# A change to a kernel

A Trainium2 kernel in raw Bass. Each change is traced through the code before it is run; then its result is given, and at the end why.

## The inputs

From the reference program:

~~~python
D_MODEL = 1024
BATCH = 1
SEQ = 256
DEPTH = 2
N_A = DEPTH // 2
N_B = DEPTH - N_A
GLA_HEADS = 4
GLA_QK = D_MODEL // 2
GLA_V = D_MODEL
GLA_HEAD_K = GLA_QK // GLA_HEADS
GLA_HEAD_V = GLA_V // GLA_HEADS
GATE_RANK = 16
GATE_TAU = 16.0
GLA_CHUNK = 64
GLA_IN = 2 * GLA_QK + 2 * GLA_V + GATE_RANK
SB_HEADS = 16
SB_HEAD_DIM = D_MODEL // SB_HEADS
BLOCK_Q = 128
D_FF = 4 * D_MODEL
DEEPNORM_ALPHA = (2.0 * DEPTH) ** 0.25
DEEPNORM_BETA = (8.0 * DEPTH) ** -0.25
LN_EPS = 1e-5
RMS_EPS = 1e-6
HEAD_DIM = 64
N_FOX_HEADS = D_MODEL // (2 * HEAD_DIM)
N_RET_HEADS = D_MODEL // (2 * HEAD_DIM)
FOX_WIDTH = N_FOX_HEADS * HEAD_DIM
RET_WIDTH = N_RET_HEADS * HEAD_DIM
MIX_WIDTH = FOX_WIDTH + RET_WIDTH
D_FF_2 = -(-8 * D_MODEL // (3 * 128)) * 128
CONV_WIDTH = 3
PLE_DIM = 256
Q_BLOCK = 128
RET_CHUNK = 128
ROPE_BASE = 10000.0
NORM_EPS = 1e-6
GN_EPS = 1e-5
IN_SIZES = (FOX_WIDTH, FOX_WIDTH, FOX_WIDTH, N_FOX_HEADS, RET_WIDTH, RET_WIDTH, RET_WIDTH, RET_WIDTH)
def setup_inputs(seed=0):
    out = dict(first_inputs(seed))
    for name, value in second_inputs(seed + 1).items():
        if name != "x":
            out[name + "_2"] = value
    return out
def setup_inputs(seed=0):
    import zlib
    import numpy as np
    out = dict(_drawn_inputs(seed))
    spreads = {}
    factors = {'gla_b_a': 4.48,
     'gla_norm_g': 8.0,
     'forget_bias_2': 25.52,
     'conv_b_2': 8.0,
     'ple_norm_w_2': 5.037}
    for name, (base, spread) in spreads.items():
        noise = np.random.default_rng([zlib.crc32(name.encode()), seed]).standard_normal(out[name].shape)
        drawn = base * np.exp(spread * noise) if base else spread * noise
        out[name] = __import__('jax').numpy.asarray(drawn.astype(out[name].dtype))
    for name, factor in factors.items():
        out[name] = (out[name] * factor).astype(out[name].dtype)
    return out
~~~

## The kernel

This version passes the check below. Parts that the changes do not touch are left out, as marked.

~~~python
import concourse.bass as bass
from concourse import mybir
from contextlib import ExitStack
import numpy as np
S = 256
D = 1024
NT = D // 128
FF = 4096
FF2 = 2816
DEPTH = 2
CW = 2048
N_UP = FF // 256
# ... lines 13 to 17 left out
GLA_H, SB_H, FOX_H, RET_H = 4, 16, 8, 8
# ... lines 19 to 27 left out
C_IN = [C_B2 + PER_B2 * n for n in range(DEPTH)]
# ... lines 29 to 33 left out
RAW, SPLIT = 6, 3
# ... lines 35 to 43 left out
def build_program(nc, xT, xtok, lnp, wstream, wa1, wa2, wf, fbias, pT, params, consts, decay, out):
# ... lines 45 to 47 left out
    with ctx:
        def sb(name, shape, dt=f32):
            return ctx.enter_context(nc.sbuf_tensor(name, shape, dt))
        def sem(name):
            return ctx.enter_context(nc.semaphore(name))
# ... lines 53 to 55 left out
        hT = sb("hT", [128, NT, S])
        xs = sb("xs", [128, NT, 2, S], f32r)
        xhi, xlo = xs[:, :, 0, :], xs[:, :, 1, :]
# ... lines 59 to 82 left out
        def par(name, i):
            return pv[:, PV[name] + i:PV[name] + i + 1]
        ident, blk, tri, neg = (const(n, 128) for n in ("ident", "blk", "tri", "neg"))
# ... lines 86 to 95 left out
        yf, sqf, qf, kf, gf, hf = (flat(t) for t in (y, sq, qT, kT, gT, hT))
# ... lines 97 to 106 left out
        acc = ctx.enter_context(nc.psum_tensor("acc", [128, NT, S], f32))
        ring = ctx.enter_context(nc.psum_tensor("ring", [128, 4, 512], f32))
        def bank(i):
            return ring[:, i, :]
        def acc_bank(i):
            return acc[:, 2 * i:2 * i + 2, :].rearrange("p t s -> p (t s)")
        def in_bank(j):
            return j if j < 4 else j % 2
        raw_in = [sem(f"raw_in{i}") for i in range(RAW)]
        hi_made, lo_made = sem("hi_made"), sem("lo_made")
        chunk_used = sem("chunk_used")
        gemm_free = sem("gemm_free")
        v_half = sem("v_half")
        const_in, wa1_in, par_in, dec_in, p_in = (sem(n) for n in ("const_in", "wa1_in", "par_in", "dec_in", "p_in"))
        x_in = [sem(f"x_in{q}") for q in range(4)]
        half_in, half_hi, half_lo = sem("half_in"), sem("half_hi"), sem("half_lo")
        zeros_made = sem("zeros_made")
        piece_in = [sem(f"piece_in{q}") for q in range(3)] + [raw_in[0]]
        piece_hi, piece_lo = sem("piece_hi"), sem("piece_lo")
        out_made, out_in = sem("out_made"), sem("out_in")
        acc_zero, acc_done, out_done = sem("acc_zero"), sem("acc_done"), sem("out_done")
        xh_made, x_made, h_made = sem("xh_made"), sem("x_made"), sem("h_made")
        y_made, mean_done, yc_made = sem("y_made"), sem("mean_done"), sem("yc_made")
        sq_made, var_done, rs_made = (sem(n) for n in ("sq_made", "var_done", "rs_made"))
        up_half, half_cross, half_sum, half_sq, half_hid = (sem("last_" + n) for n in ("up", "cross", "sum", "sq", "hi"))
        hid_cross, hid_sq, hid_hi, hid_lo = (sem(n) for n in ("hid_cross", "hid_sq", "hid_hi", "hid_lo"))
        a_cross, a_sum, g_cross, g_sum = (sem(n) for n in ("a_cross", "a_sum", "g_cross", "g_sum"))
        a_copied, conv_step, conv_made, gelu_made = (sem(n) for n in ("a_copied", "conv_step", "conv_made", "gelu_made"))
        prod_made, prod_hi, prod_lo = sem("prod_made"), sem("prod_hi"), sem("prod_lo")
        p_hi, p_lo, sig_made = sem("p_hi"), sem("p_lo"), sem("sig_made")
        wf_made, r_col_done, r_col_copied = sem("wf_made"), sem("r_col_done"), sem("r_col_copied")
        silu_made, sq_summed = sem("silu_made"), sem("sq_summed")
        z_scaled, gelu_scaled = sem("z_scaled"), sem("gelu_scaled")
        pick_made = sem("pick_made")
        proj_done = sem("proj_done")
# ... lines 142 to 147 stand in the diff
             "a1_done", "a1_copied", "gate_done", "ln", "cum", "exp", "kend", "dec", "attd", "attc", "attm",
             "ktd", "ktc", "ud", "st", "od", "sq", "var", "rs"))
        signs_made = sem("signs_made")
        s_z, s_abs, s_ln, s_sp, s_hi, s_L, s_lw, s_w, s_wm, s_o = (sem("sb_" + n) for n in ("z", "abs", "ln", "sp", "hi", "L", "lw", "w", "wm", "o"))
        wf_in = sem("wf_in")
        f_part, f_copied = sem("fox_part"), sem("fox_copied")
        f_log, f_logit, f_ln, f_cum, f_z, f_mx, f_e, f_p, f_td, f_tc, f_o = (
            sem("fox_" + n) for n in ("log", "logit", "lnf", "cum", "z", "mx", "e", "p", "td", "tc", "o"))
        r_swap, r_rdy, r_s, r_m, r_o, r_vs, r_vc, r_sq, r_var, r_rs = (
            sem("ret_" + n) for n in ("swap", "rdy", "s", "m", "o", "vs", "vc", "sq", "var", "rs"))
        def tok(t, half):
            return slice(t * D + half * 512, t * D + half * 512 + 512)
        def ln_bank(n, t, half):
            return acc_bank(2 * t + half) if n % 2 else bank(2 * t + half)
        def turn_bank(n, t, half):
            return bank(2 * t + half) if n % 2 else acc_bank(2 * t + half)
        def four(ap):
            return ap.rearrange("p (f s) -> p f s", f=4)
        def x_part(x, t, half):
            return x[:, 4 * half:4 * half + 4, t * 128:t * 128 + 128]
        def piece(q):
            return slice(q * 512, q * 512 + 512)
        def half(i):
            return slice(i * 1024, i * 1024 + 1024)
        def gains(n):
            return kf if n == 2 else sqf
        def sb_bank(h):
            return acc_bank(2 + h % 2) if h // 2 % 2 else bank(2 + h % 2)
        class Own:
            def __init__(self, eng, s):
                self.eng, self.s, self.n = eng, s, 0
            def mark(self, ins):
                self.n += 1
                ins.then_inc(self.s, 1)
# ... lines 182 to 184 left out
            def sync(self, ins):
                self.need(self.mark(ins))
# ... lines 187 to 210 left out
        def split_hi(act, c, m=0, per=RAW):
# ... lines 212 to 216 left out
            act.copy(whi[:, c % SPLIT, :], raw[:, c % RAW, :]).then_inc(hi_made, 1)
        def split_lo(dve, c, m=0, per=RAW):
# ... lines 219 to 223 left out
            dve.tensor_tensor(wlo[:, c % SPLIT, :], raw[:, c % RAW, :], whi[:, c % SPLIT, :].bitcast(f32),
                              ALU.subtract).then_inc(lo_made, 1)
        @block.tensor
        def _(pe):
# ... lines 228 to 231 left out
            def gemm(c, b, x_need=None, m=0, between=None):
# ... lines 233 to 235 left out
                if x_need is not None:
                    for k in range(NT):
                        if k % 2 == 0:
                            pe.wait_ge(x_made, 4 * x_need + k // 2 + 1)
# ... lines 240 to 252 left out
            def rows_wide(c, b, second, ts=(0, 1), X=None, before_second_bank=None):
                wh, wl = whi[:, c % SPLIT, :], wlo[:, c % SPLIT, :]
                pe.wait_ge(lo_made, c + 1)
                for t in ts:
                    at = slice(t * 128, t * 128 + 128)
                    in_two = X is not None and t == 1 and second == 0
                    if X is not None:
                        pe.wait_ge(*((first_lo, 2) if in_two else (x_made, 4 * X + 2 * t + second + 1)))
                    if t and before_second_bank is not None:
                        pe.wait_ge(gemm_free, before_second_bank)
                    for i in range(4):
                        if in_two and i == 2:
                            pe.wait_ge(x_made, 4 * X + 3)
# ... lines 266 to 281 left out
            def first_gemm():
# ... lines 283 to 285 left out
                for q in range(4):
                    pe.wait_ge(*((piece_lo, q + 1) if q < 3 else (lo_made, 1)))
                    pe.wait_ge(x_made, q + 1)
                    for k in (2 * q, 2 * q + 1):
                        for t in range(2):
                            w = slice(k * 256 + t * 128, k * 256 + t * 128 + 128)
                            mm = three(bank(0)[:, t * 256:t * 256 + 256], whi[:, 0, w], wlo[:, 0, w], xhi[:, k, :],
                                       xlo[:, k, :], k == 0 and t == 0, k == NT - 1, skip_group_check=True)
                mm.then_inc(chunk_used, 1)
            def wide_gemm(c, b, x_need=None, mc=0, between=None, by_halves=False):
                pe.wait_ge(lo_made, mc + (c + 1))
                wh, wl = whi[:, c % SPLIT, :], wlo[:, c % SPLIT, :]
                order = ([(k, t) for k in range(NT) for t in range(2)] if x_need is not None else
                         [(k, t) for t in range(2) for k in range(NT)])
                for k, t in order:
                    if x_need is not None and k % 2 == 0 and t == 0:
                        pe.wait_ge(x_made, 4 * x_need + k // 2 + 1)
# ... lines 303 to 305 left out
                    pe.matmul(bank(b + t)[:, 0:256], wl[:, w], xhi[:, k, :], start=k == 0, stop=False,
                              skip_group_check=True)
                    mm = pe.matmul(bank(b + t), wh[:, w], xs[:, k, :, :].rearrange("p a s -> p (a s)"), start=False,
                                   stop=k == NT - 1, skip_group_check=True)
                    if by_halves and k == NT - 1 and t == 0:
                        mm.then_inc(up_half, 1)
                mm.then_inc(chunk_used, 1)
            def wide_half(c, X, t):
                at = slice(t * 128, t * 128 + 128)
# ... lines 315 to 317 left out
                for k in range(NT):
                    if t == 1 and k == 0:
                        pe.wait_ge(first_lo, {2: 1, 5: 3}[X])
                    elif k % 4 == (2 if t == 1 and k < 4 else 0):
                        pe.wait_ge(x_made, 4 * X + 2 * t + k // 4 + 1)
                    for f in range(2):
                        w, o = slice(k * 256 + f * 128, k * 256 + f * 128 + 128), two(bank(f))
                        pe.matmul(o[:, 0, at], wl[:, w], xhi[:, k, at], start=t == 0 and k == 0, stop=False,
                                  skip_group_check=True)
                        mm = pe.matmul(o[:, :, at], wh[:, w], xs[:, k, :, at], start=False, stop=k == NT - 1,
# ... lines 328 to 340 stand in the diff
                        mm = three(two(acc_bank(1))[:, f, at], wh[:, w], wl[:, w], xhi[:, k, at], xlo[:, k, at],
                                   t == 0 and k == 0 and f == 0, k == NT - 1, skip_group_check=True)
                if t == 1:
                    mm.then_inc(chunk_used, 1)
            def rows_half(n, c, t, half, l1, l2, first, last, ks=range(2)):
                o, wh, wl = ln_bank(n, t, half), whi[:, c % SPLIT, :], wlo[:, c % SPLIT, :]
                for k in range(2):
                    w = slice(k * D + half * 512, k * D + half * 512 + 512)
                    at = slice(t * 128, t * 128 + 128)
                    pe.matmul(o, l1[:, k, at], wh[:, w], start=first and k == 0, stop=False, skip_group_check=True)
                    pe.matmul(o, l1[:, k, at], wl[:, w], start=False, stop=False, skip_group_check=True)
                    mm = pe.matmul(o, l2[:, k, at], wh[:, w], start=False, stop=last and k == 1, skip_group_check=True)
                return mm
            def busy(o, n):
                for _ in range(n):
                    pe.matmul(o, ident, cosT, start=True, stop=True, skip_group_check=True)
            def turn(n, t, src):
                for half in range(2):
                    in_two = n < 3 and t == 1 and half == 0
                    pe.wait_ge(*((first_h, n + 1) if in_two else (ln_h, 4 * n + 2 * t + half + 1)))
                    for f in range(4):
                        if in_two and f == 2:
                            mm.then_inc(first_T, 1)
                            pe.wait_ge(ln_h, 4 * n + 2 * t + half + 1)
                        at = t * D + half * 512 + f * 128
                        to = acc_bank(1) if in_two and f >= 2 else turn_bank(n, t, half)
                        mm = pe.transpose(to[:, f * 128:f * 128 + 128], src[:, at:at + 128], ident)
                    mm.then_inc(ln_T, 1)
            def last_two(n, a, b, src, early):
                (ca, *xa), (cb, *xb) = a, b
                for half in range(2):
                    rows_half(n, ca, 0, half, *xa, False, False)
                yield
                for half in range(2):
                    rows_half(n, cb, 0, half, *xb, False, True).then_inc(ln_acc, 1)
                for half in range(2):
# ... lines 377 to 379 left out
                turn(n, 0, src)
# ... lines 381 to 383 left out
                turn(n, 1, src)
            def rows_end(n, c0, X, early):
                def x_of(j):
                    return xhi[:, 2 * j:2 * j + 2, :], xlo[:, 2 * j:2 * j + 2, :]
                pe.wait_ge(lo_made, c0 + 3)
                pe.wait_ge(x_made, 4 * X + 3)
# ... lines 390 to 392 left out
                pe.wait_ge(x_made, 4 * X + 4)
                for _ in end:
                    pass
            def rows_product(n, c0, X, before_second, early):
                for j in range(2):
                    pe.wait_ge(lo_made, c0 + j + 1)
                    pe.wait_ge(x_made, 4 * X + j + 1)
                    for t in range(2):
                        if j == 0 and t == 1:
                            before_second()
                        for half in range(2):
                            mm = rows_half(n, c0 + j, t, half, xhi[:, 2 * j:2 * j + 2, :], xlo[:, 2 * j:2 * j + 2, :],
# ... lines 405 to 421 left out
            def ple_projection(c, L):
                pe.wait_ge(lo_made, c + 1)
                pe.wait_ge(p_lo, L + 1)
                for j in range(4):
                    pe.wait_ge(y_made, 4 * (2 + 3 * L) + j + 1)
# ... lines 427 to 432 left out
            def product_by_rows(c0, X, before_high, after_first):
                for j in range(4):
                    c = c0 + j
                    pe.wait_ge(lo_made, c + 1)
                    pe.wait_ge(x_made, 4 * X + j + 1)
# ... lines 438 to 469 left out
            def mlp(n, x_need, last_src, early):
                c0, free, h0, m1 = C_MLP[n], FREE[f"mlp{n}"], N_UP * n, 2 * n + 1
                def hid(i):
                    return hhi[:, i % 3, :, :], hlo[:, i % 3, :, :]
                def step(i, m=0):
                    cu = c0 + 2 * i - 1
                    if i > 1:
                        pe.wait_ge(gemm_free, m * 6 + (free + i - 1))
                    wide_gemm(cu, 2 * (i % 2), mc=m * 12, by_halves=i == N_UP - 1)
                    if i == N_UP - 1:
                        return
                    pe.wait_ge(hid_lo, m * 6 + (h0 + i))
                    pe.wait_ge(lo_made, m * 12 + (cu + 2))
                    for t in range(2):
                        for half in range(2):
                            mm = rows_half(m1, cu + 1, t, half, *hid(i - 1), i == 1, False)
                    mm.then_inc(chunk_used, 1)
                wide_half(c0, x_need, 1)
                for i in range(1, 3):
                    step(i)
                with pe.Fori(0, (N_UP - 4) // 6) as m:
                    for i in range(3, 9):
                        step(i, m)
                step(N_UP - 1)
                pe.wait_ge(hid_lo, h0 + N_UP - 1)
                pe.wait_ge(lo_made, c0 + 2 * N_UP - 1)
                end = last_two(m1, (c0 + 2 * N_UP - 2, *hid(N_UP - 2)), (c0 + 2 * N_UP - 1, *hid(N_UP - 1)), last_src, early)
                next(end)
                pe.wait_ge(hid_lo, h0 + N_UP)
                pe.wait_ge(lo_made, c0 + 2 * N_UP)
                for _ in end:
                    pass
# ... lines 502 to 625 left out
            def sb_first_rows():
                rows_wide(C_SB_IN, 0, 0, (0,), 3)
                pe.wait_ge(x_made, 4 * 3 + 2)
# ... lines 629 to 638 left out
            def sb_sums(h):
                b = sb_bank(h)
                high, low = (sp_part(t, h) for t in (hhi, hlo))
# ... lines 642 to 649 left out
            def sb_values(p):
                if p >= 4:
                    pe.wait_ge(x_made, 4 * 4 + p // 2 - 1)
# ... lines 653 to 664 left out
            def out_rows(j, t):
                if t == 0:
                    pe.wait_ge(lo_made, C_SB_O + j + 1)
                    pe.wait_ge(x_made, 4 * 4 + j + 1)
                for half in range(2):
                    mm = rows_half(2, C_SB_O + j, t, half, xhi[:, 2 * j:2 * j + 2, :], xlo[:, 2 * j:2 * j + 2, :], j == 0, False)
# ... lines 671 to 681 left out
            sb_values(5)
            pe.wait_ge(s_w, 14)
            out_rows(0, 1)
            sb_values(6)
            sb_sums(14)
            sb_sums(15)
# ... lines 688 to 694 stand in the diff
                    if L == 0:
                        pe.wait_ge(wf_made, 1)
                    pe.wait_ge(y_made, 4 * 3 * L + 4)
                    by_fours(wf_sb[:, L, :, :]).then_inc(f_part, 1)
                def forget_fold():
                    pe.wait_ge(f_copied, L + 1)
                    pe.matmul(acc[0:FOX_H, 1, :], fold, a1_sb, start=True, stop=True,
                              skip_group_check=True).then_inc(f_log, 1)
                def scale_column():
                    pe.wait_ge(rs_made, 3 * L + 1)
                    for t in range(2):
                        mm = pe.matmul(acc[:, 4, t:t + 1], rs1[:, t * 128:t * 128 + 128], ident[:, 0:1],
                                       start=(t == 0), stop=True, skip_group_check=True)
                    mm.then_inc(r_col_done, 1)
                def fox_scores(p):
# ... lines 710 to 715 left out
                    for part in range(4):
                        for h in (2 * p, 2 * p + 1):
# ... lines 718 to 722 left out
                            elif part == 1:
                                pe.matmul(b[:, 128:384], q[:, 128:256], k, start=False, stop=False,
                                          skip_group_check=True)
                            elif part == 2:
# ... lines 727 to 731 left out
                def fox_turn(p):
                    for h in (2 * p, 2 * p + 1):
                        b, P = bank(2 + h % 2), sqf[:, (h % 2) * 384:(h % 2) * 384 + 384]
                        pe.wait_ge(f_p, FOX_H * L + h + 1)
                        pe.transpose(b[:, 0:128], P[:, 0:128], ident)
                        pe.transpose(b[:, 128:256], P[:, 128:256], ident)
                        pe.transpose(b[:, 256:384], P[:, 256:384], ident).then_inc(f_td, 1)
# ... lines 739 to 741 left out
                    pe.wait_ge(f_tc, FOX_H * L + 2 * p + 2)
                    value_pair(p, p * 128, sqf[:, 768:1152], sqf[:, 1152:1536]).then_inc(f_o, 2)
                for j in range(14):
                    if j >= 4:
                        if j not in (5, 11):
                            pe.wait_ge(gemm_free, FREE[f"in{L}"] + (j - 3 if j < 6 else j - 1))
# ... lines 748 to 754 stand in the diff
                        forget_logits()
                    if j == 1:
                        squares_sum(3 * L, acc[:, 7, :])
                        forget_fold()
                    if j == 3:
# ... lines 760 to 784 left out
                def variances():
                    for e in range(2):
                        pe.wait_ge(r_sq, 2 * L + e + 1)
                        pe.wait_ge(x_made, 4 * (X + 1) + e + 1)
                        pe.matmul(acc_bank(e), blk, yf[:, 1024 + e * 512:1536 + e * 512], start=True,
# ... lines 790 to 799 left out
            for t in range(NT):
                pe.wait_ge(sq_made, 4 * 6 + (t // 2 + 1 if t < 6 else t - 2))
                mm = pe.matmul(bank(0)[:, 0:S], ones, sq[:, t, :], start=(t == 0), stop=(t == NT - 1))
            mm.then_inc(var_done, 1)
        @block.scalar
        def _(act):
            own = Own(act, act_own)
            for q in range(4):
                act.dma_start(pair(hT, q), xT[:, 2 * q:2 * q + 2, :]).then_inc(x_in[q], 16)
            def x_high(X, src, waits):
                for j in range(4):
                    act.wait_ge(*waits(j))
                    act.copy(pair(xhi, j), src(j)).then_inc(xh_made, 1)
            def from_h(X):
                return lambda j: (h_made, H_OF[X] + j + 1)
            def squares(n, src, made, base, last=False):
                for j in range(4):
                    act.wait_ge(made, base + j + 1)
                    if last and j == 3:
                        for t in (6, 7):
                            act.activation(sq[:, t, :], src[:, t, :], ACT.Square).then_inc(sq_made, 1)
                    else:
                        act.activation(pair(sq, j), pair(src, j), ACT.Square).then_inc(sq_made, 1)
# ... lines 823 to 828 left out
            def layer_norm(n, X, last=False):
                def scale(t):
                    act.wait_ge(ln_mean, 2 * n + t + 1)
                    st = ln_st[:, t, :]
                    own.sync(act.activation(gf[:, 0:1024], yf[:, t * D:t * D + D], ACT.Square, bias=st[:, 2:3],
                                            accum_out=st[:, 3:4]))
                    own.sync(act.activation(st[:, 4:5], st[:, 3:4], ACT.Ln, bias=eps_col[LN_EPS], scale=1 / D))
                    act.activation(st[:, 4:5], st[:, 4:5], ACT.Exp, scale=-0.5).then_inc(ln_rs, 1)
                def high_weighted(t, half):
                    act.wait_ge(ln_T, 4 * n + 2 * t + half + 1)
                    b = four(turn_bank(n, t, half))
# ... lines 840 to 845 stand in the diff
                    if in_two:
                        act.wait_ge(first_T, n + 1)
                        act.copy(x_part(xhi, 1, 0)[:, 0:2, :], four(turn_bank(n, 1, 0))[:, 0:2, :]).then_inc(first_hi, 1)
                    act.wait_ge(ln_T, 4 * n + 2 * t + half + 1)
                    b = four(acc_bank(1) if in_two else turn_bank(n, t, half))
                    k = slice(2 if in_two else 0, 4)
                    act.copy(x_part(xhi, t, half)[:, k, :], b[:, k, :]).then_inc(xh_made, 1)
                def keep(t, half):
                    act.wait_ge(x_made, 4 * X + 2 * t + half + 1)
                    return act.copy(x_part(hT, t, half), four(turn_bank(n, t, half)))
                def ahead_high(part):
# ... lines 857 to 861 left out
                    ins = act.copy(whi[:, c % SPLIT, cols], raw[:, c % RAW, cols])
                    if part:
                        ins.then_inc(hi_made, 1)
                scale(0)
                ahead_high(0)
                (high_weighted if last else high)(0, 0)
                (high_weighted if last else high)(0, 1)
                ahead_high(1)
                scale(1)
                if last:
                    act.wait_ge(ln_h, 4 * n + 2)
                    keep(0, 0)
                for half in range(2):
                    (high_weighted if last else high)(1, half)
                if last:
                    act.wait_ge(ln_h, 4 * n + 4)
                    keep(0, 1)
                    keep(1, 0).then_inc(y_made, 2)
                    keep(1, 1).then_inc(y_made, 2)
            def load_gb(n):
                act.dma_start(gains(n), lnp[n]).then_inc(gb_in, 16)
            def weighted_high(n, w, i0, j):
                act.wait_ge(y_made, 4 * n + j + 1)
                for t in (2 * j, 2 * j + 1):
                    ins = act.activation(xhi[:, t, :], hT[:, t, :], ACT.Copy, scale=par(w, i0 + t))
                ins.then_inc(xh_made, 1)
            def squares_of_h(n, last=False):
                squares(n, hT, y_made, 4 * n, last)
            def evacuate(c, n, dest, between, first_row, rows_done):
                for j in range(n):
                    split_hi(act, c + j + AHEAD)
                    row = j - first_row
                    if row in (1, 3):
                        b = j % 4 - 1
                        act.wait_ge(v_half, rows_done + row // 2 + 1)
                        act.copy(v_rows(0, row // 2), bank(b)).then_inc(gemm_free, 1)
                        act.wait_ge(chunk_used, c + j + 1)
                        act.copy(v_rows(1, row // 2), bank(b + 1)).then_inc(gemm_free, 1)
                    elif row not in (0, 2):
# ... lines 901 to 910 left out
            def mlp(n):
                c0, free, h0 = C_MLP[n], FREE[f"mlp{n}"], N_UP * n
                def crossed(c, i, m=0):
                    act.wait_ge(chunk_used, m * 12 + (c + 1))
                    act.copy(pair(qT, i % 3), cross_half(2 * (i % 2))).then_inc(hid_cross, 1)
                def high(i, m=0):
                    s = i % 3
                    act.wait_ge(hid_sq, m * 6 + (h0 + i + 1))
                    act.copy(hhi[:, s, :, :], pair(qT, s)).then_inc(hid_hi, 1)
                def step(i, m=0):
                    cu = c0 + 2 * i - 1
                    split_hi(act, cu + AHEAD, m, 12)
                    crossed(cu, i, m)
                    high(i, m)
                    split_hi(act, cu + 1 + AHEAD, m, 12)
                split_hi(act, c0 + AHEAD)
                crossed(c0, 0)
                high(0)
                for i in range(1, 3):
                    step(i)
                with act.Fori(0, (N_UP - 4) // 6) as m:
                    for i in range(3, 9):
                        step(i, m)
                i, cu = N_UP - 1, c0 + 2 * N_UP - 3
                s = i % 3
                split_hi(act, cu + AHEAD)
                def last_crossed(t):
                    act.wait_ge(*((chunk_used, cu + 1) if t else (up_half, n + 1)))
                    act.copy(qT[:, 2 * s + t, :], cross_half(2 * (i % 2))[:, t, :]).then_inc(hid_cross if t else half_cross, 1)
                def last_high(t):
                    act.wait_ge(*((hid_sq, h0 + i + 1) if t else (half_sq, n + 1)))
                    act.copy(hhi[:, s, t, :], qT[:, 2 * s + t, :]).then_inc(hid_hi if t else half_hid, 1)
                last_crossed(0)
                last_high(0)
                last_crossed(1)
                last_high(1)
                split_hi(act, cu + 1 + AHEAD)
            def ffn(L):
# ... lines 949 to 954 left out
                def a_crossed(c, i, m=0):
                    act.wait_ge(chunk_used, m * RAW + (c + 1))
                    act.copy(two(yf[:, 0:512]), cross_half(0)).then_inc(a_cross, 1)
                def g_crossed(c, i, m=0):
                    act.wait_ge(chunk_used, m * RAW + (c + 1))
                    act.copy(two(yf[:, 512:1024]), cross_half(2)).then_inc(g_cross, 1)
                def high(i, m=0):
                    s = i % 2
                    act.wait_ge(prod_made, m * 2 + (b + i + 1))
                    act.copy(hhi[:, s, :, :], two(gf[:, s * 512:s * 512 + 512])).then_inc(prod_hi, 1)
# ... lines 965 to 988 left out
            for q in range(4):
                act.wait_ge(x_in[q], 16)
                act.copy(pair(xhi, q), pair(hT, q)).then_inc(xh_made, 1)
                act.wait_ge(piece_in[q], 16)
                act.copy(whi[:, 0, piece(q)], raw[:, 0, piece(q)]).then_inc(piece_hi if q < 3 else hi_made, 1)
            for i in range(2):
                act.wait_ge(raw_in[1] if i else half_in, 16)
                act.copy(whi[:, 1, half(i)], raw[:, 1, half(i)]).then_inc(hi_made if i else half_hi, 1)
            for dst, src in ((pv[:, :], params), (wa2_sb, wa2), (fb_sb[:, :], fbias)):
                act.dma_start(dst, src).then_inc(par_in, 16)
            act.dma_start(cst[:, :], consts).then_inc(const_in, 16)
            def a1_copy():
                act.wait_ge(a1_done, 1)
                act.copy(a1_sb, acc[:, 0, :]).then_inc(a1_copied, 1)
                act.wait_ge(x_made, 4)
# ... lines 1004 to 1014 left out
            def gate_exp():
                act.wait_ge(g_cum, 2)
                act.activation(yf[:, 0:1024], yf[:, 0:1024], ACT.Exp, scale=1 / 16).then_inc(g_exp, 1)
                act.activation(sqf[:, 0:1024], yf[:, 1024:2048], ACT.Exp, scale=1 / 16).then_inc(g_exp, 1)
                act.activation(sqf[:, 1024:2048], yf[:, 1024:2048], ACT.Exp, scale=-1 / 16).then_inc(g_exp, 1)
# ... lines 1020 to 1023 left out
            def keys_copied():
                act.wait_ge(g_ktd, 1)
                own.mark(act.copy(yf[:, 0:512], acc_bank(0)))
                act.copy(yf[:, 512:1024], acc_bank(1)).then_inc(g_ktc, 1)
                for t in range(2):
                    act.wait_ge(g_attd, t + 1)
                    act.copy(sqf[:, 1024 + t * 512:1536 + t * 512], acc_bank(2 + t)).then_inc(g_attc, 1)
# ... lines 1031 to 1036 left out
            def high_of_o(h):
                act.wait_ge(h_made, H_OF[1] + h + 1)
                act.copy(pair(xhi, h), pair(y, h)).then_inc(xh_made, 1)
# ... lines 1040 to 1079 left out
            def sb_out_high(j):
# ... lines 1081 to 1083 left out
                act.copy(pair(xhi, j), pair(acc, j % 2)).then_inc(xh_made, 1)
# ... lines 1085 to 1115 left out
            for L in range(DEPTH):
                X = 6 + 4 * L
# ... lines 1118 to 1129 left out
                def p_high():
                    act.wait_ge(p_in, 16 * (L + 1))
                    act.copy(hhi[:, 2, :, :], two(gf[:, 1024:1536])).then_inc(p_hi, 1)
# ... lines 1133 to 1135 left out
                act.copy(r_col[:, :], acc[:, 4, 0:2]).then_inc(r_col_copied, 1)
# ... lines 1137 to 1144 left out
                def v_evacuate(j, part):
                    act.wait_ge(r_col_copied, L + 1)
                    act.wait_ge(gemm_free, FREE[f"in{L}"] + j - 1)
                    for t in range(2):
                        if t:
                            act.wait_ge(chunk_used, C_IN[L] + j + 1)
                        else:
                            act.wait_ge(v_half, 4 + 2 * L + part + 1)
                        act.activation(v_rows(t, part), bank(t), ACT.Copy, scale=r_col[:, t:t + 1]).then_inc(gemm_free, 1)
# ... lines 1154 to 1180 left out
                act.wait_ge(chunk_used, C_IN[L] + 14)
                for j in range(2):
                    act.wait_ge(f_o, FOX_H * L + 4 * j + 4)
                    act.copy(pair(xhi, j), pair(acc, j)).then_inc(xh_made, 1)
# ... lines 1185 to 1187 left out
                for j in range(2):
                    act.wait_ge(r_var, 2 * L + j + 1)
                    power(rs[:, j * 512:j * 512 + 512], acc_bank(j), 1 / 64, GN_EPS).then_inc(r_rs, 1)
                split_hi(act, C_OUT[L] + 1 + AHEAD)
                for j in range(2):
                    act.wait_ge(h_made, H_OF[X + 1] + j + 1)
                    act.copy(pair(xhi, 2 + j), pair(y, 2 + j)).then_inc(xh_made, 1)
# ... lines 1195 to 1223 left out
        def _(dve):
            own = Own(dve, dve_own)
            def x_low(X, src, js=range(4)):
                for j in js:
                    dve.wait_ge(xh_made, 4 * X + j + 1)
                    dve.tensor_tensor(pair(xlo, j), src(j), pair(xhi, j).bitcast(f32), ALU.subtract).then_inc(x_made, 1)
# ... lines 1230 to 1232 left out
            def layer_norm(n, X, last=False):
                dest = yf if last else hf
                def residual(t, half):
# ... lines 1236 to 1239 left out
                    return own.mark(dve.scalar_tensor_tensor(yf[:, tok(t, half)], hf[:, tok(t, half)], ALPHA,
                                                             ln_bank(n, t, half), ALU.mult, ALU.add,
                                                             accum_out=ln_st[:, t, half:half + 1]))
                def centre(t):
# ... lines 1244 to 1246 left out
                    return [own.mark(dve.scalar_tensor_tensor(hf[:, tok(t, half)], yf[:, tok(t, half)], st[:, 2:3],
                                                              gains(n)[:, half * 512:half * 512 + 512], ALU.add, ALU.mult))
                            for half in range(2)]
                def normed(t, half, centred):
# ... lines 1251 to 1253 left out
                    at = half * 512
                    if not last and t == 1 and half == 0:
                        dve.scalar_tensor_tensor(dest[:, D:D + 256], hf[:, D:D + 256], ln_st[:, 1, 4:5],
                                                 gains(n)[:, D:D + 256], ALU.mult, ALU.add).then_inc(first_h, 1)
                        at = 256
                    to = slice(t * D + at, t * D + half * 512 + 512)
# ... lines 1260 to 1273 stand in the diff
                        b = four(acc_bank(1) if in_two else turn_bank(n, t, half))
                        if in_two:
                            dve.wait_ge(first_hi, n + 1)
                            dve.tensor_tensor(x_part(xlo, 1, 0)[:, 0:2, :], four(turn_bank(n, 1, 0))[:, 0:2, :],
                                              x_part(xhi, 1, 0)[:, 0:2, :].bitcast(f32), ALU.subtract).then_inc(first_lo, 1)
                        k = slice(2 if in_two else 0, 4)
                        dve.wait_ge(xh_made, 4 * X + 2 * t + half + 1)
                        dve.tensor_tensor(x_part(xlo, t, half)[:, k, :], b[:, k, :],
                                          x_part(xhi, t, half)[:, k, :].bitcast(f32), ALU.subtract).then_inc(x_made, 1)
                if n == 0:
                    dve.wait_ge(xt_in, 16)
                dve.wait_ge(gb_in, 16 * (n + 1))
                residual(0, 0)
                own.need(residual(0, 1))
                c = centre(0)
# ... lines 1289 to 1300 stand in the diff
                    for t in (2 * j, 2 * j + 1):
                        ins = dve.scalar_tensor_tensor(xlo[:, t, :], hT[:, t, :], par(w, i0 + t),
                                                       xhi[:, t, :].bitcast(f32), ALU.mult, ALU.subtract)
                    ins.then_inc(x_made, 1)
            def sum_squares(n):
                dve.wait_ge(sq_made, 4 * n + 4)
# ... lines 1307 to 1309 left out
            def final_norm():
                for t in range(NT):
                    dve.wait_ge(y_made, 4 * 6 + t // 2 + 1)
                    n = own.mark(dve.tensor_scalar(kT[:, t, :], hT[:, t, :], par("fin_w", t), None, ALU.mult))
# ... lines 1314 to 1317 left out
            def mlp(n):
                c0, free, h0 = C_MLP[n], FREE[f"mlp{n}"], N_UP * n
                def hidden(i, m=0):
# ... lines 1321 to 1328 left out
                    dve.tensor_tensor(hlo[:, s, :, :], pair(qT, s), hhi[:, s, :, :].bitcast(f32),
                                      ALU.subtract).then_inc(hid_lo, 1)
# ... lines 1331 to 1353 left out
                def last_low(t):
                    dve.wait_ge(*((hid_sq, h0 + i + 1) if t else (half_sq, n + 1)))
                    dve.wait_ge(*((hid_hi, h0 + i + 1) if t else (half_hid, n + 1)))
                    ins = dve.tensor_tensor(hlo[:, s, t, :], qT[:, 2 * s + t, :], hhi[:, s, t, :].bitcast(f32),
                                            ALU.subtract)
                    if t:
                        ins.then_inc(hid_lo, 1)
# ... lines 1361 to 1377 left out
            def ffn(L):
# ... lines 1379 to 1381 left out
                def a_part(c, i, m=0):
                    s = i % 2
                    at, half = yf[:, 1024:1536], yf[:, 0:512]
                    dve.wait_ge(a_cross, m * 2 + (b + i + 1))
                    dve.tensor_tensor(two(at), main_half(0), two(half), ALU.add).then_inc(a_sum, 1)
                    dve.wait_ge(a_sum, m * 2 + (b + i + 1))
                    pad = qf[:, s * 516:s * 516 + 516].rearrange("p (t s) -> p t s", t=2)
                    dve.tensor_tensor(pad[:, :, 2:258], two(at), wide(rs1, 2), ALU.mult).then_inc(a_copied, 1)
                def conv(i, m=0):
                    s = i % 2
                    dve.wait_ge(a_copied, m * 2 + (b + i + 1))
                    for step in range(3):
                        for t in range(2):
                            o = kf[:, s * 512 + t * 256:s * 512 + t * 256 + 256]
                            at = s * 516 + t * 258 + 2 - step
                            tile = m * 4 + (2 * i + t)
                            w = pv[:, bass.ds(tile + (PV["conv_w"] + (3 * L + 2 - step) * FT), 1)]
                            if step == 0:
                                bias = pv[:, bass.ds(tile + (PV["conv_b"] + L * FT), 1)]
                                ins = dve.tensor_scalar(o, qf[:, at:at + 256], w, bias, ALU.mult, ALU.add)
                            else:
                                ins = dve.scalar_tensor_tensor(o, qf[:, at:at + 256], w, o, ALU.mult, ALU.add)
                        ins.then_inc(conv_step if step < 2 else conv_made, 1)
                        if step < 2:
                            dve.wait_ge(conv_step, m * 4 + (2 * (b + i) + step + 1))
                def g_total(i, m=0):
                    dve.wait_ge(g_cross, m * 2 + (b + i + 1))
                    dve.tensor_tensor(two(yf[:, 1536:2048]), main_half(2), two(yf[:, 512:1024]), ALU.add).then_inc(g_sum, 1)
                def gated(c, i, m=0):
# ... lines 1411 to 1418 left out
                    dve.tensor_tensor(gf[:, s * 512:s * 512 + 512], kf[:, 1024 + s * 512:1536 + s * 512],
                                      yf[:, 1536:2048], ALU.mult).then_inc(prod_made, 1)
                def low(i, m=0):
                    s = i % 2
                    dve.wait_ge(prod_made, m * 2 + (b + i + 1))
                    dve.wait_ge(prod_hi, m * 2 + (b + i + 1))
                    dve.tensor_tensor(hlo[:, s, :, :], two(gf[:, s * 512:s * 512 + 512]), hhi[:, s, :, :].bitcast(f32),
                                      ALU.subtract).then_inc(prod_lo, 1)
# ... lines 1427 to 1451 left out
            dve.memset(yf[:, 0:256], 0.0).then_inc(zeros_made, 1)
            for q in range(4):
                x_low(0, lambda j: pair(hT, j), [q])
                dve.wait_ge(*((piece_hi, q + 1) if q < 3 else (hi_made, 1)))
                dve.tensor_tensor(wlo[:, 0, piece(q)], raw[:, 0, piece(q)], whi[:, 0, piece(q)].bitcast(f32),
                                  ALU.subtract).then_inc(piece_lo if q < 3 else lo_made, 1)
            for i in range(2):
                dve.wait_ge(*((hi_made, 2) if i else (half_hi, 1)))
                dve.tensor_tensor(wlo[:, 1, half(i)], raw[:, 1, half(i)], whi[:, 1, half(i)].bitcast(f32),
                                  ALU.subtract).then_inc(lo_made if i else half_lo, 1)
# ... lines 1462 to 1473 left out
            for h in range(GLA_H):
                s = slice(h * 256, h * 256 + 256)
                last = dve.tensor_tensor_scan(b4[:, s], scanm, yf[:, s], 0.0, ALU.mult, ALU.add)
            last.then_inc(g_cum, 1)
            dve.wait_ge(g_cum, 1)
            b3 = b4.rearrange("p (a c) -> p a c", c=64)
            dve.tensor_tensor(yf[:, 0:1024].rearrange("p (a c) -> p a c", c=64), b3[:, :, 63:64].to_broadcast([128, 16, 64]),
                              b3, ALU.subtract).then_inc(g_cum, 1)
# ... lines 1482 to 1493 left out
            for L in range(DEPTH):
                w = pv[:, PV["attn_w"] + 8 * L:PV["attn_w"] + 8 * L + 8].unsqueeze(2).to_broadcast([128, NT, 32])
                ins = dve.tensor_tensor(wf_sb[:, L, :, :], wf_sb[:, L, :, :], w, ALU.mult)
            ins.then_inc(wf_made, 1)
            split_lo(dve, 7 + AHEAD)
            split_lo(dve, 8 + AHEAD)
            for n in range(3):
                dve.wait_ge(g_ud, max(n + 1, 2))
                for h in range(GLA_H):
                    u = acc_bank(2 * (n % 2) + h // 2)[:, (h % 2) * 256:(h % 2) * 256 + 256]
                    at = n * 1024 + h * 256
                    if n == 0:
                        ins = dve.tensor_copy(misc[:, at:at + 256], u)
                    else:
                        d = sqf[:, h * 256 + n * 64 + 63:h * 256 + n * 64 + 64]
                        ins = dve.scalar_tensor_tensor(misc[:, at:at + 256], misc[:, at - 1024:at - 768], d, u,
                                                       ALU.mult, ALU.add)
                ins.then_inc(g_st, 1)
# ... lines 1512 to 1516 left out
            for h in range(GLA_H):
                dve.wait_ge(g_rs, h + 1)
                own.sync(dve.tensor_tensor(pair(y, h), pair(acc, h), wide(rs[:, h * 256:h * 256 + 256], 2), ALU.mult))
                for e in range(2):
                    t = 2 * h + e
                    ins = dve.scalar_tensor_tensor(y[:, t, :], y[:, t, :], par("gla_g", e), gT[:, t, :],
                                                   ALU.mult, ALU.mult)
                ins.then_inc(h_made, 1)
# ... lines 1525 to 1531 left out
            dve.wait_ge(x_made, 8)
# ... lines 1533 to 1545 left out
            def sb_softplus(h):
                s, a = (h % 4) * 384, gf[:, (h % 5) * 384:(h % 5) * 384 + 384]
                dve.wait_ge(s_ln, h + 1)
                dve.scalar_tensor_tensor(yf[:, s:s + 384], sb_bank(h)[:, 0:384], 0.0, a, ALU.max, ALU.add).then_inc(s_sp, 1)
            def sb_low(h):
# ... lines 1551 to 1554 left out
                dve.tensor_tensor(sp_part(hlo, h), yf[:, s:s + 384], sp_part(hhi, h).bitcast(f32), ALU.subtract).then_inc(s_L, 1)
# ... lines 1556 to 1588 left out
            for L in range(DEPTH):
                X = 6 + 4 * L
# ... lines 1591 to 1614 left out
                for a in (0, 64):
                    ins = dve.scalar_tensor_tensor(cum_hl[a + 32:a + 32 + FOX_H, :], cum[:, 2, :], -1.0,
# ... lines 1617 to 1623 left out
                def centre_values():
# ... lines 1625 to 1628 left out
                    for t in range(2):
                        ins = dve.scalar_tensor_tensor(by_head[:, t], v_sum[:, t, :].unsqueeze(2).to_broadcast([128, RET_H, 64]),
# ... lines 1631 to 1733 left out
        def _(pool):
# ... lines 1735 to 1761 left out
            for L in range(DEPTH):
# ... lines 1763 to 1765 left out
                for a in (0, 32, 64, 96):
                    r = slice(a, a + FOX_H)
                    ins = pool.tensor_copy(pick[r, :, :], ident[r, r].unsqueeze(2).to_broadcast([FOX_H, FOX_H, 128]))
# ... lines 1769 to 1781 left out
def _stream(i):
    w = i["gla_w_in"][0]
    parts = [_cols(w[:, 0:1024]), _wide_cols(w[:, 1024:2048]), _cols(w[:, 2048:3072]), _rows(i["gla_w_o"][0])]
    def mlp(n):
        up, down = _cols(i["mlp_w_up"][n]), _rows(i["mlp_w_down"][n])
        parts.append(up[0:1])
        for s in range(1, N_UP):
            parts.extend([up[s:s + 1], down[s - 1:s]])
        parts.append(down[N_UP - 1:])
# ... lines 1791 to 1798 left out
        parts.extend((_wide_cols if p is fv or p is rv else _cols)(p) for p in (fq, fk, fv, rq, rk, rv, rg))
# ... lines 1800 to 1862 left out
~~~

## The check

Each version is built for the chip and then run in the instruction-level simulator with its race detector on. The run must end, and the outputs must be finite and agree with the reference within bounds. A version can fail by a data race, a semaphore race, a deadlock, NaN or inf, wrong values, a read of memory that it has not written, or a refusal by the build. The simulator fills memory that was never written with NaN and refuses most reads of bytes that still belong to an earlier tile.

## Change 1, to the kernel above

~~~diff
--- before.py
+++ after.py
@@ -142,6 +142,7 @@
         xt_in, gb_in = sem("xt_in"), sem("gb_in")
         first_h, first_T, first_hi, first_lo = (sem("first_" + n) for n in ("h", "T", "hi", "lo"))
         ln_acc, ln_mean, ln_rs, ln_h, ln_T = (sem("ln_" + n) for n in ("acc", "mean", "rs", "h", "T"))
+        tile_hi, tile_lo = sem("tile_hi"), sem("tile_lo")
         dve_own, act_own, pool_own = sem("dve_own"), sem("act_own"), sem("pool_own")
         (a1_done, a1_copied, gate_done, g_ln, g_cum, g_exp, g_kend, g_dec, g_attd, g_attc, g_attm, g_ktd, g_ktc,
          g_ud, g_st, g_od, g_sq, g_var, g_rs) = (sem("gla_" + n) for n in (
@@ -328,13 +329,17 @@
                                        skip_group_check=True)
                 if t == 1:
                     mm.then_inc(chunk_used, 1)
-            def gemm_half(c, X, t):
+            def gemm_half(c, X, t, ks):
                 at = slice(t * 128, t * 128 + 128)
-                if t == 0:
+                if t == 0 and ks[0] == 0:
                     pe.wait_ge(lo_made, c + 1)
                 wh, wl = whi[:, c % SPLIT, :], wlo[:, c % SPLIT, :]
-                for k in range(NT):
-                    if k % 4 == 0:
+                for k in ks:
+                    if t == 1 and k < 3:
+                        pe.wait_ge(tile_lo, k + 1)
+                    elif t == 1 and k == 3:
+                        pe.wait_ge(x_made, 4 * X + 3)
+                    elif k % 4 == 0:
                         pe.wait_ge(x_made, 4 * X + 2 * t + k // 4 + 1)
                     for f in range(2):
                         w = slice(k * 256 + f * 128, k * 256 + f * 128 + 128)
@@ -688,7 +693,7 @@
             out_rows(1, 1)
             sb_values(7)
             rows_end(2, C_SB_O, 4, lambda: wide_half(C_MLP[1], 5, 0))
-            mlp(1, 5, yf, lambda: gemm_half(C_IN[0], 6, 0))
+            mlp(1, 5, yf, lambda: gemm_half(C_IN[0], 6, 0, range(4)))
             for L in range(DEPTH):
                 X = 6 + 4 * L
                 def forget_logits():
@@ -748,7 +753,8 @@
                     if j in (4, 5, 10, 11):
                         rows_wide(C_IN[L] + j, 0, j % 2, (0, 1), None, FREE[f"in{L}"] + {4: 2, 10: 10}[j] if j % 2 == 0 else None)
                     elif L == 0 and j == 0:
-                        gemm_half(C_IN[0], 6, 1)
+                        gemm_half(C_IN[0], 6, 0, range(4, 8))
+                        gemm_half(C_IN[0], 6, 1, range(8))
                     else:
                         gemm(C_IN[L] + j, in_bank(j), X if j == 0 else None)
                     if j == 0:
@@ -840,6 +846,8 @@
                     for f in range(4):
                         ins = act.activation(x_part(xhi, t, half)[:, f, :], b[:, f, :], ACT.Copy,
                                              scale=par("attn_w", 4 * half + f))
+                        if t == 1 and half == 0 and f < 3:
+                            ins.then_inc(tile_hi, 1)
                     ins.then_inc(xh_made, 1)
                 def high(t, half):
                     in_two = t == 1 and half == 0
@@ -1260,14 +1268,19 @@
                     dve.scalar_tensor_tensor(dest[:, to], hf[:, to], ln_st[:, t, 4:5],
                                              gains(n)[:, D + at:D + half * 512 + 512], ALU.mult,
                                              ALU.add).then_inc(ln_h, 1)
-                def low_weighted(t):
-                    for half in range(2):
-                        dve.wait_ge(xh_made, 4 * X + 2 * t + half + 1)
-                        b = four(turn_bank(n, t, half))
-                        for f in range(4):
-                            ins = dve.scalar_tensor_tensor(x_part(xlo, t, half)[:, f, :], b[:, f, :], par("attn_w", 4 * half + f),
-                                                           x_part(xhi, t, half)[:, f, :].bitcast(f32), ALU.mult, ALU.subtract)
-                        ins.then_inc(x_made, 1)
+                def low_weighted(t, half):
+                    in_tiles = t == 1 and half == 0
+                    b = four(turn_bank(n, t, half))
+                    for f in range(4):
+                        if in_tiles and f < 3:
+                            dve.wait_ge(tile_hi, f + 1)
+                        elif in_tiles or f == 0:
+                            dve.wait_ge(xh_made, 4 * X + 2 * t + half + 1)
+                        ins = dve.scalar_tensor_tensor(x_part(xlo, t, half)[:, f, :], b[:, f, :], par("attn_w", 4 * half + f),
+                                                       x_part(xhi, t, half)[:, f, :].bitcast(f32), ALU.mult, ALU.subtract)
+                        if in_tiles and f < 3:
+                            ins.then_inc(tile_lo, 1)
+                    ins.then_inc(x_made, 1)
                 def low(t):
                     for half in range(2):
                         in_two = t == 1 and half == 0
@@ -1289,12 +1302,21 @@
                 normed(0, 0, c[0])
                 normed(0, 1, c[1])
                 residual(1, 0)
-                (low_weighted if last else low)(0)
+                if last:
+                    low_weighted(0, 0)
+                else:
+                    low(0)
                 own.need(residual(1, 1))
                 c = centre(1)
+                if last:
+                    low_weighted(0, 1)
                 normed(1, 0, c[0])
                 normed(1, 1, c[1])
-                (low_weighted if last else low)(1)
+                if last:
+                    low_weighted(1, 0)
+                    low_weighted(1, 1)
+                else:
+                    low(1)
             def weighted_low(X, w, i0, js=range(4)):
                 for j in js:
                     dve.wait_ge(xh_made, 4 * X + j + 1)
~~~

### Trace

1. The diff, in order.
- Semaphores: `tile_hi` and `tile_lo` are new.
- `gemm_half` gains `ks`. Its t=1 waits become `tile_lo` 1..3 for k=0..2 and `x_made` 4X+3 at k=3. The `lo_made` wait is kept only when `ks[0] == 0`. The target is `acc_bank(1)`.
- `mlp(1, 5, yf, ...)`: the early part is now k=0..3 of token half 0.
- At L=0, j=0, `gemm_half` runs k=4..7 of t=0, then k=0..7 of t=1.
- ACT `high_weighted` adds `tile_hi` increments on f=0,1,2 of (t=1, half=0).
- DVE `low_weighted` takes one half. For (1,0) it waits on `tile_hi` per tile and increments `tile_lo`. It reads `turn_bank(n, 1, 0)` and writes xlo.
- DVE order: (0,0) comes before `own.need(residual(1,1))`, (0,1) after `centre(1)`, and (1,0) and (1,1) after both `normed(1, ...)`.

2. Which norm is this, and which banks? `m1 = 2 * n + 1` with mlp n=1 gives norm n=3. The consumer `gemm_half(C_IN[0], 6, ...)` gives X=6. `turn_bank(n, t, half)` for odd n is `bank(2 * t + half)`: (0,0) is bank 0, (0,1) bank 1, (1,0) bank 2, (1,1) bank 3. In `turn`, `in_two = n < 3 and ...` is false, so all four transposes of (1,0) go to bank 2, and `ln_T` reaches 15 after the fourth.

3. Are the semaphore counts right? `tile_hi` gets one increment each from f=0,1,2, ending at 3. The fourth activation increments `xh_made` to 4·6+3 = 27. DVE waits for tile_hi 1, 2, 3, then xh_made 27. It raises `tile_lo` to 1, 2, 3 and `x_made` to 27 after f=3. PE at t=1 waits for tile_lo 1, 2, 3 at k=0,1,2, x_made 27 at k=3, and 28 at k=4, where `k % 4 == 0` gives 24+2+1+1. At t=0 it waits for 25 at k=0 and 26 at k=4. Each semaphore has one incrementing engine, and the printed calls give one pass with weighted tiles, so starting from zero is right.

4. Can the moved DVE work close a cycle? The early part waits for lo_made and x_made 25, which comes from DVE (0,0). That needs xh_made 25, hence ln_T 13 from `turn(n, 0, src)`. The exact place of `early` in `last_two` is left out. The new early part waits for strictly less than the old one, so any position that worked still works. `turn(n, 1, src)` waits for ln_h 15, made by `normed(1, 0)`, which follows DVE (0,1). That one waits for xh_made 26, and ACT issues it before `scale(1)`. `scale(1)` waits for the mean of t=1, produced around `centre(1)`, which now precedes `low_weighted(0, 1)`. ACT `keep(0, 0)` waits for x_made 25 and ln_h 14, both earlier. No cycle is visible.

5. Is the accumulation intact? The start flag is `t == 0 and k == 0 and f == 0`, in the early call only. Later pieces go on in `acc_bank(1)` with start false, so the bits for t=1 columns are clear at first touch and those matmuls overwrite. The printed order between the two parts is `turn(n, 1, src)` into banks 2 and 3, then the j=0 call. `mm.then_inc(chunk_used, 1)` is still under `t == 1`, so it fires once. `wh` and `wl` of chunk C_IN[0] stay held until then, as chunk_used guards their release.

6. Are the xlo and xhi bytes ready for each k? For t=1, k=0, `tile_lo` 1 follows the DVE write of xlo tile 0, columns 128..255. That write itself waited for tile_hi 1, after the xhi write. The transitive order covers both operands. The same holds for k=1 and 2, and x_made 27 covers k=3. At k=4 of t=0, x_made 26 covers tiles 4..7, columns 0..127.

7. Now two engines on one bank. ACT issues four activations for (1,0), each reading `b[:, f, :]` of bank 2, all 128 partitions. After the first completes, `tile_hi` is 1. DVE, done with `normed(1, 1)` or still finishing it, then passes `dve.wait_ge(tile_hi, f + 1)` for f=0 and runs `scalar_tensor_tensor` with in0 `b[:, 0, :]`, also bank 2. Meanwhile ACT has f=1 in its queue with no wait in front of it, reading columns 128..255 of bank 2. Does anything order ACT f=1 with DVE f=0? ACT waits on nothing between tiles; its last wait was ln_T 15. DVE f=0 waits only for tile_hi 1, not 2. Nothing orders them.

8. Could timing or another wait hide it? DVE must finish `normed(1, 1)` before tile 0, while ACT needs ln_T 15 from `turn` half 0, which needs only ln_h 15. DVE may therefore be late for f=0, but that is no ordering, and the purpose of the per-tile semaphores is exactly to run DVE behind ACT inside the half. Pairs (ACT 1, DVE 0), (ACT 2, DVE 0 or 1) and (ACT 3, DVE 0..2) all lack an order.

9. Does it matter that both are reads of different columns? The Trainium skill's PSUM page says that ScalarE read with VectorE read on one bank × quadrant raises `PSUM_COLLISION`, disjoint columns included, and colliding readers get wrong data. The addresses differ but the bank and all quadrants agree. The removed code waited for `xh_made` 4X+2t+half+1, after the fourth ACT tile, so ACT had left the bank before DVE entered. `keep` shows the reverse direction: it waits for x_made before ACT rereads the bank.

10. Do the other halves have this problem? (0,0), (0,1) and (1,1) still wait for xh_made at f=0, so ACT has finished its four reads there. `keep(0, 0)` reads bank 0 after x_made 25. `keep(0, 1)` reads bank 1 after x_made 26, now produced later but still awaited. ACT f reads in bank 2 during PE's `turn` half 1 into bank 3 are disjoint. DVE's move of (0,1) after `centre(1)` touches only bank 1, and PE's early product is in `acc_bank(1)`.

11. Operands are legal: the DVE instruction has one PSUM tensor input, an SBUF pointer scalar and an SBUF tensor, as before. The added memory is two semaphores only.

12. Weighing: counts, data order and accumulation hold. The fault is the unordered ACT and DVE access to PSUM bank 2 in tiles 0..3 of the second token half of norm 3. The expected failure is a PSUM bank conflict, reported by the race detector. Some doubt remains as to whether the check flags two reads, or sees them only when they overlap in time.

Verdict before the run: it fails with a data race (chance of passing: 17 in 100).

### Result

The version failed with a data race.

~~~text
PsumBankConflict: PSUM bank conflict (core 0): DVE READ(ring) and the earlier Activation READ(ring) both use PSUM bank 6, partitions 0-31, and nothing orders them: the earlier instruction is Activation instruction #352 and engine DVE is only synchronized with Activation instructions through #349.
Prior Instruction I-7183 : ACT Activation out=[dt.float32r@xs_set+1664:[[4096, 128], [1, 128]]] in=[dt.float32@ring_set+1408:[[2048, 128], [1, 128]], 0, dt.float32@pv_set+73:[[302, 128], [1, 1]], 0] func=ActivationFunctionType.Copy  update:S[xh_made]++1
Current Instruction I-8760 : DVE TensorScalarPtr wait:S[tile_hi]>=1 out=[dt.float32r@xs_set+384:[[4096, 128], [1, 128]]] in=[dt.float32@ring_set+1024:[[2048, 128], [1, 128]], dt.float32@pv_set+70:[[302, 128], [1, 1]], dt.float32@xs_set+128:[[4096, 128], [1, 128]]] op0=AluOpType.mult reverse0=False op1=AluOpType.subtract reverse1=False apply_transpose=False is_tensor_scalar_addr=False is_scalar_tensor_tensor=True is_tensor_tensor_scan=False negate_second_output=False  update:S[tile_lo]++1
~~~

## Trying a fix

Steps 7 to 9 found it: `tile_hi` 1 covers Activation #349, tile 0; #352 is tile 3, column 1408 = 1024 + 384 of `ring` bank 2, PSUM bank 6. ACT alone must read that bank; copying each tile to `hT`, free since `ln_h` 14, feeds DVE.

~~~diff
--- before.py
+++ after.py
@@ -845,4 +845,6 @@
                     b = four(turn_bank(n, t, half))
                     for f in range(4):
+                        if t == 1 and half == 0:
+                            act.copy(x_part(hT, t, half)[:, f, :], b[:, f, :])
                         ins = act.activation(x_part(xhi, t, half)[:, f, :], b[:, f, :], ACT.Copy,
                                              scale=par("attn_w", 4 * half + f))
@@ -884,6 +886,5 @@
                 if last:
                     act.wait_ge(ln_h, 4 * n + 4)
-                    keep(0, 1)
-                    keep(1, 0).then_inc(y_made, 2)
+                    keep(0, 1).then_inc(y_made, 2)
                     keep(1, 1).then_inc(y_made, 2)
             def load_gb(n):
@@ -1271,5 +1272,5 @@
                 def low_weighted(t, half):
                     in_tiles = t == 1 and half == 0
-                    b = four(turn_bank(n, t, half))
+                    b = x_part(hT, t, half) if in_tiles else four(turn_bank(n, t, half))
                     for f in range(4):
                         if in_tiles and f < 3:
~~~

DVE no longer touches bank 2, and each `tile_hi` follows both the `hT` copy and the xhi write. The early copies land in flat columns 0 to 1023 of `hf`, which DVE last read before `ln_h` 14, awaited before `keep(0, 0)`. `y_made` still rises by 4, now from `keep(0, 1)` and `keep(1, 1)`. The remaining risk is a left-out consumer of `y_made` that relied on the dropped `x_made` 27 wait, or another hidden fault. Chance of passing: 85 in 100.

The patched version passed the check.

The run confirms that the patch cures the fault in the simulator; nothing was run on a chip. It keeps all three `tile_hi` handoffs. `keep(1, 0)` becomes four copies, one ahead of each activation, and the first rise of `y_made` no longer waits for `x_made` 27. "ACT alone must read that bank" is too strong: separate banks would serve too. "DVE no longer touches bank 2" holds for this half only; `sb_softplus` also reads `bank(2)`.

## Why change 1 failed

The deciding rule is the message's and the PSUM page's: two engines may not use one bank and quadrant at once, reads against reads included. Before the change, DVE's wait for `xh_made` after the fourth tile protected these lines. On a chip the run could end with `PSUM_COLLISION` and wrong values if the two streams overlap.

The trace in hindsight. The cause was reached. Step 7 decides it: "Nothing orders them". Step 8's list includes the reported pair, and step 9 supplies the rule.

Step 12 has one false place: "PSUM bank 2". `bank(2)` is PSUM bank 6. Its "tiles 0..3" holds for the two engines together: the unordered reads are among Activation tiles 1 to 3 and DVE tiles 0 to 2, in the pairs that step 8 lists. DVE tile 3 waits for `xh_made` 27, and Activation tile 0 is covered by `tile_hi` 1.

The result settles step 12's doubt: the detector does flag two reads, by missing order. Step 4 rests partly on left-out lines around `early` and `centre`, as does step 5's order between the two product parts. The trace named no second fault, and the patched version showed none.

To carry over. When a per-bank handoff between any two of TensorE, ScalarE and VectorE is cut into tiles, check that the first engine has left the whole PSUM bank and quadrant before the second enters, even if both only read disjoint columns. If the two engines are to overlap, finer semaphores need a split across banks or quadrants to match, or a copy in SBUF for one of them to read.
